# A change to a kernel

A Trainium2 kernel in raw Bass. Each change is traced through the code before it is run; then its result is given, and at the end why.

## The inputs

From the reference program:

~~~python
D_MODEL = 1024
BATCH = 1
SEQ = 1024
DEPTH = 2
DEC_BATCH = 8
DEC_SEQ = 8
PAST_LEN = 8192
PAGE_SIZE = 128
GLA_HEADS = 4
GLA_DK = 32
GLA_DV = 64
GLA_WIDTH = GLA_HEADS * GLA_DV
GLA_LOWRANK = 16
GLA_GATE_TAU = 16.0
GLA_CHUNK = 32
LRU_WIDTH = 256
LRU_BLOCKS = 4
LRU_BLOCK_W = LRU_WIDTH // LRU_BLOCKS
CONV_WIDTH = 4
LRU_C = 8.0
MLA_HEADS = 8
MLA_NOPE = 64
MLA_ROPE = 32
MLA_V = 64
MLA_WIDTH = MLA_HEADS * MLA_V
MLA_Q_LORA = 256
MLA_KV_LORA = 128
ROPE_THETA = 10000.0
ATTN_Q_BLOCK = 128
MIX_WIDTH = GLA_WIDTH + LRU_WIDTH + MLA_WIDTH
D_FF = -(-8 * D_MODEL // (3 * 256)) * 256
DEEPNORM_ALPHA = (2.0 * DEPTH) ** 0.25
DEEPNORM_BETA = (8.0 * DEPTH) ** -0.25
IN_SIZES = (GLA_HEADS * GLA_DK, GLA_HEADS * GLA_DK, GLA_WIDTH, GLA_WIDTH, GLA_LOWRANK,
            LRU_WIDTH, LRU_WIDTH, MLA_Q_LORA, MLA_KV_LORA, MLA_ROPE)
IN_COLS = sum(IN_SIZES)
kernel_name = 'hybrid_gla_rglru_mla_deepnorm_adaln_step'
~~~

The reference program's inputs, by name, type and shape:

~~~text
x_prompt: float32 [1, 1024, 1024]
x_sample: float32 [8, 8, 1024]
c_prompt: float32 [1, 1024]
c_sample: float32 [8, 1024]
state_gla: float32 [2, 8, 4, 32, 64]
state_lru: float32 [2, 8, 256]
state_conv: float32 [2, 8, 3, 256]
cache_ckv: float32 [2, 640, 128, 128]
cache_krope: float32 [2, 640, 128, 32]
page_table: int32 [8, 64]
ln_in_g: float32 [1024]
ln_in_b: float32 [1024]
w_ada: float32 [2, 1024, 6144]
b_ada: float32 [2, 6144]
w_in: float32 [2, 1024, 1712]
gla_w_gate: float32 [2, 16, 128]
gla_b_gate: float32 [2, 128]
gla_norm_g: float32 [2, 64]
lru_conv_w: float32 [2, 4, 256]
lru_conv_b: float32 [2, 256]
lru_w_a: float32 [2, 4, 64, 64]
lru_b_a: float32 [2, 256]
lru_w_x: float32 [2, 4, 64, 64]
lru_b_x: float32 [2, 256]
lru_lambda: float32 [2, 256]
mla_q_norm_g: float32 [2, 256]
mla_w_uq: float32 [2, 256, 8, 96]
mla_kv_norm_g: float32 [2, 128]
mla_w_uk: float32 [2, 128, 8, 64]
mla_w_uv: float32 [2, 128, 8, 64]
w_out: float32 [2, 1024, 1024]
ln1_g: float32 [2, 1024]
ln1_b: float32 [2, 1024]
ffn_w_gu: float32 [2, 1024, 5632]
ffn_w_down: float32 [2, 2816, 1024]
ln2_g: float32 [2, 1024]
ln2_b: float32 [2, 1024]
~~~

## The kernel

This version passes the check below. Parts that the changes do not touch are left out, as marked.

~~~python
from contextlib import ExitStack
import numpy as np
import concourse.bass as bass
from concourse import mybir
F32 = mybir.dt.float32
BF16 = mybir.dt.bfloat16
F32R = mybir.dt.float32r
I32 = mybir.dt.int32
ALU = mybir.AluOpType
ACT = mybir.ActivationFunctionType
AX = mybir.AxisListType
P = 128
D = 1024
KD = D // P
DEPTH = 2
assert DEPTH == 2
TP = 1024
SB, ST = 8, 8
# ... lines 19 to 43 left out
CB = LOWRANK + QL + L + ROPE
# ... lines 45 to 47 left out
M_SH1, M_SC1, M_G1, M_SH2, M_SC2, M_G2 = 0, 8, 16, 24, 32, 40
# ... lines 49 to 92 left out
def build(nc, a, out, n_phys):
    ctx = ExitStack()
    with ctx:
# ... lines 96 to 101 left out
        HT = at("hT", o_ht, [P, KD, T])
# ... lines 103 to 108 left out
        ADA = at("adaT", o, [P, 48, 9]); o += up(48 * 36)
        PRM = at("params", o, [P, Q_N]); o += up(Q_N * 4)
        EPS = at("eps", o, [P, 2]); o += up(32)
# ... lines 112 to 117 left out
        RS = at("ln_rstd", o, [P, 2, 1]); o += up(32)
# ... lines 119 to 138 left out
        def bank(i, n=1):
            return PSUM[:, i:i + n, :].rearrange("p b x -> p (b x)")
# ... lines 141 to 144 left out
        def sem(name):
            s = held[-1].enter_context(nc.semaphore(name))
            taken.append(s.num)
            return s
# ... lines 149 to 172 left out
        def bc(ap, n):
            return ap.unsqueeze(len(ap.shape)).to_broadcast(list(ap.shape) + [n])
# ... lines 175 to 186 left out
        def row_norm(name, y_row, g_row, b_row, added, yc):
# ... lines 188 to 206 left out
            def root(act, blk):
                n = rows(LT_ORDER[blk])
                act.wait_ge(st, blk + 1)
                act.activation(SD[0:n, blk % 2, 0:1], MV[0:n, blk % 2, 1:2], ACT.Sqrt, bias=EPS[0:n, 0:1]).then_inc(sq, 1)
            def finish(dve, lk, blk):
                n = rows(LT_ORDER[blk])
                dve.wait_ge(st, blk + 1)
                dve.scalar_tensor_tensor(y_row(blk)[0:n], halves(ln_psum(blk)[0:n]), MV[0:n, blk % 2, 0:1],
                                         halves(g_row[0:n]), ALU.subtract, ALU.mult).then_inc(nm, 1)
# ... lines 216 to 218 left out
                dve.scalar_tensor_tensor(y_row(blk)[0:n], y_row(blk)[0:n], RS[0:n, blk % 2, :], halves(b_row[0:n]),
                                         ALU.mult, ALU.add).then_inc(yc, 1)
# ... lines 221 to 223 left out
        def group_norm(name, zr, g_col, b_col, sh, sc, added, rows_at, back_psum):
            tr, st, sq, rs, nm = (sem(name + x) for x in ("_rows_in_psum", "_mean_var", "_std", "_rstd", "_row_done"))
            tb, ea, ed, xd, pm = (sem(name + x) for x in (
# ... lines 227 to 246 left out
            def back(pe, g, c):
# ... lines 248 to 252 left out
                if c == 4 and g == 2 and late:
                    pe.wait_ge(ea, 8)
                    pe.wait_ge(ed, 8)
# ... lines 256 to 266 left out
            def scale(dve, lk, blk):
# ... lines 268 to 274 left out
            def root(act, blk):
                n = rows(order[blk])
                act.wait_ge(st, blk + 1)
                act.activation(SD[0:n, blk % 2, 0:1], MV[0:n, blk % 2, 1:2], ACT.Sqrt, bias=EPS[0:n, 0:1]).then_inc(sq, 1)
            def norm(act, blk):
# ... lines 280 to 283 left out
                act.activation(zr(blk)[0:n], halves(ln_psum(blk)[0:n]), ACT.Identity, bias=SD[0:n, blk % 2, 1:2],
                               scale=RS[0:n, blk % 2, :]).then_inc(nm, 1)
            def affine(eng, o, i, k, b):
                if eng is nc.scalar:
                    return eng.activation(o, i, ACT.Identity, bias=b, scale=k)
                return eng.tensor_scalar(o, i, k, b, ALU.mult, ALU.add)
# ... lines 290 to 296 left out
            def modulate(eng, par, g, t0, t1, one=None):
                eng.wait_ge(tb, KD * (g + 1))
                eng.wait_ge(xt[par], 4 * g + 4)
                for k in range(par, KD, 2) if one is None else (par + 2 * one,):
                    affine(eng, HT[:, k, t0:t1], XT[:, k, t0:t1], ADA[:, sc + k, 0:1],
                           ADA[:, sh + k, 0:1]).then_inc(md[par], 1)
# ... lines 303 to 305 left out
            def samples(dve):
                hs = HT[:, :, TP:T].rearrange("p c (b t) -> p c b t", b=SB)
                xs = XT[:, :, TP:T].rearrange("p c (b t) -> p c b t", b=SB)
                dve.wait_ge(ea, 4 * with_samples + 4)
                dve.wait_ge(ed, 4 * with_samples + 4)
                dve.tensor_tensor(hs, xs, bc(ADA[:, sc:sc + KD, 1:9], ST), ALU.mult).then_inc(pm, 1)
                dve.wait_ge(pm, 1)
                dve.tensor_tensor(hs, hs, bc(ADA[:, sh:sh + KD, 1:9], ST), ALU.add).then_inc(md[1], 1)
            def kept(eng, g):
                eng.wait_ge(ea, 4 * g + 4)
                eng.wait_ge(ed, 4 * g + 4)
            def rows_read(pe, blk):
                pe.wait_ge(nm, blk + 1)
            def backs_read(pe, g, c):
                pe.wait_ge(ea, 4 * g + c // 2 + 1)
                pe.wait_ge(ed, 4 * g + c // 2 + 1)
            return turn, back, stats, scale, root, norm, keep, modulate, params, samples, kept, rows_read, backs_read, md
        def modulate_prompt(eng, c, sh, sc):
# ... lines 324 to 332 stand in the diff
                xs = XT[:, c, TP:T].rearrange("p (b t) -> p b t", b=SB)
                eng.tensor_tensor(hs, xs, bc(ADA[:, sc + c, 1:9], ST), ALU.mult).then_inc(done, 1)
            eng.wait_ge(done, KD)
            for c in range(KD):
                hs = HT[:, c, TP:T].rearrange("p (b t) -> p b t", b=SB)
                eng.tensor_tensor(hs, hs, bc(ADA[:, sh + c, 1:9], ST), ALU.add).then_inc(done, 1)
        def residual(eng, lk, done, tmp, ps, c, span, gate):
            t0, w = span
            wp = min(t0 + w, TP) - t0
            ins = eng.scalar_tensor_tensor(XT[:, c, t0:t0 + wp], ps[:, 0:wp], ADA[:, gate + c, 0:1],
                                           XT[:, c, t0:t0 + wp], ALU.mult, ALU.add)
            if wp < w:
                tmp = tmp[:, c % 2, :]
                lk(eng.tensor_tensor(tmp.rearrange("p (b t) -> p b t", b=SB),
                                     ps[:, wp:w].rearrange("p (b t) -> p b t", b=SB),
                                     bc(ADA[:, gate + c, 1:9], ST), ALU.mult))
                ins = eng.tensor_tensor(XT[:, c, TP:T], XT[:, c, TP:T], tmp, ALU.add)
# ... lines 350 to 355 left out
        def ada_vectors(eng, done, ps, m_0, m_1):
            eng.tensor_tensor(ADA[:, m_0:m_1], ps[:, m_0 * 9:m_1 * 9].rearrange("p (m n) -> p m n", n=9),
                              bc(PRM[:, Q_ADA + m_0:Q_ADA + m_1], 9), ALU.add).then_inc(done, 1)
            eng.wait_ge(done, 1)
            for m in (M_SC1, M_SC2):
                if not m_0 <= m < m_1:
                    continue
                eng.tensor_scalar(ADA[:, m:m + 8, :], ADA[:, m:m + 8, :], 1.0, 1.0 / ALPHA, ALU.add,
                                  ALU.mult).then_inc(done, 1)
        def of(name, at=None):
            v = a[name] if name in a else out[name]
            names = "abcdefg"[:len(v.shape) - 1]
            return v[bass.ds(layer[0] if at is None else at, 1)].rearrange(f"o {' '.join(names)} -> (o {names[0]}) {' '.join(names[1:])}")
        layer = [None]
        NA1 = 4
        AV1 = at("ada_rows_first", o_ht + 6 * T * 4, [P, NA1, 512])
        o = max(r1 + up(NBLK * D * 4), o_tokb)
        WADA = at("w_ada_first", o, [P, NA1, 4, KD, P]); o += NA1 * 4 * KD * P * 4
        assert o <= end and NA1 * 512 <= 2 * T
# ... lines 375 to 411 left out
        HIN, HIL = at("h_in_hi", o_hi, [P, KD, T]), at("h_in_lo", o_ht, [P, KD, T])
# ... lines 413 to 417 left out
        WBH0 = at("w_in_B_hi_0", o_bh, [P, KB0, CB])
        o_b = o_bh + up(KB0 * CB * 4)
        WBR, WBL = at("w_in_B", o_tokb - KD * CB * 4, [P, KD, CB]), at("w_in_B_lo", o_tokb - KD * CB * 4, [P, KD, CB])
# ... lines 421 to 463 left out
        def stage_in():
# ... lines 465 to 480 left out
                return 1 if kind == "W" else (i + n if kind == "T" else i) % 2
            rank = [sum(reader(x) == reader(g) for x in range(g + 1)) for g in range(len(items))]
            B_END, A_END = NBLK, at_item[("A", NBLK - 1, 0)] + 1
# ... lines 484 to 489 stand in the diff
                "in_h_rounded", "in_h_rest", "w_B_rounded", "w_B_rest", "w_A_rounded", "w_A_rest", "w_T_rounded", "w_T_rest"))
            s_xs, s_wg, s_li, s_out, s_g1, s_z, s_st, s_cv = (sem(x) for x in (
                "residual_stored", "gate_weights_in", "lru_weights_in", "lru_stored", "glrT_ones", "gv_gg_zeroed",
# ... lines 493 to 496 left out
            def wbh(k):
                return WBH0[:, k, :] if k < KB0 else WBH1[:, k - KB0, :]
# ... lines 499 to 504 left out
            with nc.Block() as block:
                @block.sync
                def _(sp):
                    sp.dma_start(WAR, of("w_in_A")).then_inc(s_wa, 16)
                    if layer[0] == 0:
                        sp.dma_start(CST[:, P:C_SEL], a["consts"][:, P:C_SEL]).then_inc(s_rest, 16)
                    sp.dma_start(PRM[:, 0:Q_ADA + M_G1], of("params")[:, 0:Q_ADA + M_G1]).then_inc(s_p, 16)
                    sp.dma_start(PRM[:, Q_ADA + M_G1:Q_ADA + 48],
                                 of("params", ada_row(M_G1))[:, Q_ADA + M_G1:Q_ADA + 48]).then_inc(s_p, 16)
                    sp.dma_start(PRM[:, Q_ADA + 48:Q_N], of("params")[:, Q_ADA + 48:Q_N]).then_inc(s_p, 16)
                    sp.dma_start(XKEPT, XT.rearrange("p k t -> p (k t)")).then_inc(s_xs, 16)
                    sp.wait_ge(s_xs, 16)
                    sp.dma_start(WG[0:LOWRANK], of("gla_w_gate")).then_inc(s_wg, 16)
                    sp.dma_start(WG[LOWRANK:LOWRANK + 1], of("gla_b_gate")).then_inc(s_wg, 16)
                    sp.dma_start(CVS, of("conv_state")).then_inc(s_li, 16)
                    sp.dma_start(WLRU, of("w_lru")).then_inc(s_li, 16)
                    sp.dma_start(H0, of("lru_state")).then_inc(s_li, 16)
                    sp.dma_start(GN, of("gla_norm_g").partition_broadcast(P)).then_inc(s_li, 16)
                    for j in range(NT):
# ... lines 524 to 530 left out
                        sp.dma_start(WTR[j % 3], of("w_in_T")[:, :, i * P:i * P + P]).then_inc(s_wt[j % 3], 16)
                        if j == 0:
                            sp.dma_start(GK, of("mla_kv_norm_g").partition_broadcast(P)).then_inc(s_mg, 16)
                            sp.dma_start(GQ, of("mla_q_norm_g").partition_broadcast(P)).then_inc(s_mg, 16)
                    sp.wait_ge(s_cv, 1)
                    sp.dma_start(of("conv_out"), CVO).then_inc(s_out, 16)
# ... lines 537 to 539 left out
                    sp.dma_start(of("lru_out"), HN).then_inc(s_out, 16)
# ... lines 541 to 546 left out
                def _(pe):
                    def part(g, k):
                        kind, i, n = items[g]
                        first, last = k == 0, k == KD - 1
                        if kind == "T":
                            t0, w = GROUPS[n]
                            return three_passes(pe, bank(g % 8)[:, 0:w], WTH[i % 3][:, k, :], WTL[i % 3][:, k, :],
                                                HIN[:, k, t0:t0 + w], HIL[:, k, t0:t0 + w], first, last)
                        r, t0 = rows(i), i * P
                        wh, wl, w = (WAH[:, k, :], WAL[:, k, :], CA) if kind == "A" else (wbh(k), WBL[:, k, :], CB)
                        return three_passes(pe, bank(g % 8)[0:r, 0:w], HIN[:, k, t0:t0 + r], HIL[:, k, t0:t0 + r],
# ... lines 558 to 576 left out
                        return ins
                    def lru_gate(g, c, k):
                        w, (t0, n) = k // 3, GROUPS[k % 3]
                        pe.wait_ge(s_li, 64)
# ... lines 581 to 588 stand in the diff
                                ins.then_inc(s_mm, 1)
                    for g in range(8, len(items)):
                        kind, i, n = items[g]
                        was_read(pe, g - 8)
# ... lines 593 to 606 left out
                def read(eng, par, g):
                    def put(o, i, scale=None):
                        if scale is not None and par == 0:
                            return eng.mul(o, i, scale)
                        if scale is not None:
                            return eng.tensor_scalar(o, i, scale, None, ALU.mult)
# ... lines 613 to 620 left out
                    else:
# ... lines 622 to 628 left out
                        else:
                            ins = put(LXP[:, i - 2, 3 + t0:3 + t0 + wp], ps[:, 0:wp])
                            if wp < w:
                                ins = put(LXS[:, i - 2, :, 3:3 + ST],
# ... lines 633 to 635 left out
                def _(act):
# ... lines 637 to 640 left out
                    def latent_squares():
# ... lines 642 to 651 left out
                        act.activation(RQ[:, 0], RQ[:, 0], ACT.Sqrt, scale=1.0 / QL, bias=EPS[:, 1:2]).then_inc(s_mr, 1)
# ... lines 653 to 658 left out
                    def log_gates():
# ... lines 660 to 668 left out
                        for x, (b0, b1) in enumerate(GCHUNKS):
                            n, w = gate_rows(x)
                            v = gx[0:n, b0 * P:b0 * P + w]
                            ins = act.activation(v, v, ACT.Exp, scale=-1.0)
                        lk(ins)
                        for x, (b0, b1) in enumerate(GCHUNKS):
                            n, w = gate_rows(x)
                            v = gx[0:n, b0 * P:b0 * P + w]
                            act.activation(v, v, ACT.Ln, bias=1.0).then_inc(s_a, 1)
                        act.activation(SPL[:, 1, :], SPL[:, 0, :], ACT.Ln, bias=1.0).then_inc(s_sp, 1)
# ... lines 679 to 683 left out
                    def sigmoid(g, c, k):
# ... lines 685 to 689 left out
                        act.activation(dst[:, t0:t0 + n], bank(g % 8)[:, 0:n], ACT.Sigmoid,
                                       bias=PRM[:, b + c:b + c + 1]).then_inc(s_ev[0], 1)
                    def recurrence():
                        act.wait_ge(s_cv, 1)
                        for c in range(2):
                            act.wait_ge(s_l, c + 1)
                            act.activation(LA[:, c], LR[:, c], ACT.Exp, scale=-1.0).then_inc(s_la, 1)
# ... lines 697 to 700 left out
                        for c in range(2):
                            act.wait_ge(s_ix, c + 1)
                            act.activation(LV[c], LR[:, c], ACT.Ln, bias=1.0).then_inc(s_ln, 1)
                        for c in range(2):
                            act.wait_ge(s_ln, c + 1)
                            act.activation(LV[c], LV[c], ACT.Exp, scale=-1.0).then_inc(s_lv, 1)
# ... lines 707 to 710 left out
                    def gelu(g, i, n):
                        t0, w = GROUPS[n]
                        act.wait_ge(s_mn, 1)
# ... lines 714 to 720 stand in the diff
                    for k in range(KD):
                        act.copy(WAH[:, k].bitcast(F32R), WAR[:, k]).then_inc(s_ah, 1)
                    for g, (kind, i, n) in enumerate(items):
# ... lines 724 to 747 left out
                def _(dve):
                    def split(j):
                        dve.wait_ge(s_th, j + 1)
                        dve.tensor_tensor(WTL[j % 3].bitcast(F32R), WTR[j % 3], WTH[j % 3],
                                          ALU.subtract).then_inc(s_tl, 1)
                    def kr_rope():
# ... lines 754 to 764 left out
                        dve.tensor_tensor(k1, k1, KRS[:, 0], ALU.subtract)
# ... lines 766 to 777 left out
                    def gate_kept(g, x):
# ... lines 779 to 782 left out
                        dve.scalar_tensor_tensor(gb[0:n, b0 * P:b0 * P + w], bank(g % 8)[0:n, 0:w], 0.0,
                                                 gx[0:n, b0 * P:b0 * P + w], ALU.min, ALU.subtract).then_inc(s_ev[1], 1)
                    def softplus():
                        dve.wait_ge(s_sp, 1)
                        lk(dve.tensor_scalar(SP8, PRM[:, Q_LAM:Q_LAM + 2], -1.0, 0.0, ALU.mult, ALU.max))
                        lk(dve.tensor_tensor(SP8, SP8, SPL[:, 1, :], ALU.add))
                        lk(dve.tensor_scalar(SP8, SP8, LRU_C, None, ALU.mult))
                    def conv(c):
# ... lines 791 to 794 left out
                        for sample in (False, True):
                            y, ys = XC[:, c, 0:TP], XC[:, c, TP:T].rearrange("p (b t) -> p b t", b=SB)
                            for kk in range(4):
                                w = PRM[:, Q_CW + 4 * c + kk:Q_CW + 4 * c + kk + 1]
                                x, xs = LXP[:, c, kk:kk + TP], LXS[:, c, :, kk:kk + ST]
                                o_, i_ = (ys, xs) if sample else (y, x)
                                if kk == 0:
                                    lk(dve.tensor_scalar(o_, i_, w, PRM[:, Q_CB + c:Q_CB + c + 1], ALU.mult, ALU.add))
                                else:
                                    ins = dve.scalar_tensor_tensor(o_, i_, w, o_, ALU.mult, ALU.add)
# ... lines 805 to 814 left out
                    def scan(c):
# ... lines 816 to 822 left out
                        lk(dve.tensor_tensor(us, us, H0[:, c, :], ALU.add))
                        lk(dve.memset(as_, 0.0))
                        dve.tensor_tensor_scan(XC[:, c], an, u, 0.0, ALU.mult, ALU.add).then_inc(s_h, 1)
                        dve.wait_ge(s_h, c + 1)
                        dve.tensor_copy(HN[:, c, 0:1], XC[:, c, TP - 1:TP])
                        ins = dve.tensor_copy(HN[:, c, 1:9], XC[:, c, TP:T].rearrange(
                            "p (b t) -> p b t", b=SB)[:, :, ST - 1])
# ... lines 830 to 839 stand in the diff
                        dve.tensor_tensor(WAL[:, k].bitcast(F32R), WAR[:, k], WAH[:, k], ALU.subtract).then_inc(s_al, 1)
                    for g, (kind, i, n) in enumerate(items):
                        if (kind, i) == ("A", 6):
# ... lines 843 to 847 left out
                        if (kind, i) == ("A", 3):
                            if layer[0] == 0:
# ... lines 850 to 867 left out
                    for b in range(SB if layer[0] == 0 else 0):
                        dve.tensor_scalar(IDX[:, b, 0:NCH], bc(PT[:, b], NCH), float(2 * NCH), None, ALU.mult)
                        lk(dve.tensor_scalar(IDX[:, b, NCH:NCH + 1], PT[:, b:b + 1], 2.0, None, ALU.mult))
                        lk(dve.tensor_tensor(IDX[:, b, :], IDX[:, b, :], IBASE, ALU.add))
# ... lines 872 to 925 left out
        def stage_gla():
# ... lines 927 to 947 left out
            with nc.Block() as block:
                @block.sync
                def _(sp):
                    ada_load(sp, pairs, s_aw, s_aa, NPA, NWA)
                    sp.dma_start(SSC, of("gla_state")).then_inc(s_si, 16)
                    ada_load(sp, pairs, s_aw, s_aa, NWA, len(pairs))
                    sp.wait_ge(s_s, SEQ.index(SMP) + 1)
                    sp.dma_start(of("gla_sample"), SSC).then_inc(s_out, 16)
                    sp.wait_ge(s_s, NBLK)
                    sp.dma_start(of("gla_prompt"), SR[:, 4 * SMP % 12]).then_inc(s_out, 16)
# ... lines 958 to 1066 left out
                def turned(eng, copy, g, done):
# ... lines 1068 to 1070 left out
                    copy(HT[:, c, b0 * P:b0 * P + w], bank(TURN_BANK[g])[:, 0:w]).then_inc(done, 1)
                @block.scalar
                def _(act):
# ... lines 1074 to 1111 left out
                    def rms(i):
# ... lines 1113 to 1115 left out
                        act.activation(v, v, ACT.Sqrt, scale=1.0 / DV, bias=EPS[:, 1:2]).then_inc(s_sq, 1)
# ... lines 1117 to 1139 left out
                def _(dve):
                    lk = chain(dve, "gla_dve")
                    dve.memset(bank(6)[:, 0:256], 0.0).then_inc(s_az, 1)
                    def first(p):
# ... lines 1144 to 1155 left out
                        if blk == SMP:
# ... lines 1157 to 1159 left out
                            dve.tensor_tensor(K2M, K2[0:TS, p % 2, :].unsqueeze(1).to_broadcast([TS, SB, P]),
                                              bc(CST[0:TS, C_RM:C_RM + SB], P), ALU.mult).then_inc(s_k2, 1)
# ... lines 1162 to 1180 left out
                    def states(p):
# ... lines 1182 to 1184 left out
                        if blk == SMP:
# ... lines 1186 to 1188 left out
                            dve.tensor_tensor(SSC, SSC, bank(4).rearrange("p (b v) -> p b v", b=SB),
                                              ALU.add).then_inc(s_s, 1)
# ... lines 1191 to 1203 left out
                    def squares(i):
# ... lines 1205 to 1210 left out
                        dve.tensor_reduce(GS[:, H_GLA * b0:H_GLA * b1], x.rearrange("p b (h v) -> p (b h) v", h=H_GLA),
                                          AX.X, ALU.add).then_inc(s_n, 1)
# ... lines 1213 to 1224 left out
                    for s in range(1, NBLK + 2):
# ... lines 1226 to 1231 left out
                        if s in MIXED_AT:
                            c = MIXED_AT.index(s)
                            dve.tensor_tensor(HT[:, 2 + c], LG[:, c], XC[:, c], ALU.mult).then_inc(s_mx, 1)
# ... lines 1235 to 1273 left out
        NM = at("mla_neg_max", o_small + 1536, [P, 2])
        SUMS = at("mla_sums", o_small + 1568, [P, 4])
        def stage_mla_prompt():
# ... lines 1277 to 1322 left out
            with nc.Block() as block:
                @block.sync
                def _(sp):
                    sp.dma_start(WUK0, of("mla_w_uk")[:, 0:4 * NOPE]).then_inc(s_inw, 16)
                    sp.dma_start(WUK1, of("mla_w_uk")[:, 4 * NOPE:8 * NOPE]).then_inc(s_inw, 16)
                    sp.dma_start(WUV, of("mla_w_uv")).then_inc(s_inv, 16)
                    sp.dma_start(WUQ, of("mla_w_uq")).then_inc(s_inq, 16)
                    kv, kr = TOKB[:, :, B_KV:B_KV + L], KRN
                    sp.dma_start(of("kr_prompt").rearrange("(b p) l -> p b l", p=P), kr[:, 0:SMP]).then_inc(s_out, 16)
                    sp.dma_start(of("kr_sample"), kr[0:TS, SMP, :]).then_inc(s_out, 16)
                    sp.dma_start(of("ckv_prompt").rearrange("(b p) l -> p b l", p=P), kv[:, 0:SMP]).then_inc(s_out, 16)
                    sp.dma_start(of("ckv_sample"), kv[0:TS, SMP, :]).then_inc(s_out, 16)
# ... lines 1335 to 1338 left out
                def _(pool):
# ... lines 1340 to 1346 left out
                    for n, i in enumerate(on_pool):
# ... lines 1348 to 1352 left out
                        pool.tensor_tensor(QT[64:96, s, t0:t0 + w], QT[64:96, s, t0:t0 + w],
                                           RTMP[64:96, 0:w], ALU.add).then_inc(s_rp, 1)
# ... lines 1355 to 1509 left out
                def _(act):
# ... lines 1511 to 1532 left out
                    def scale(i):
# ... lines 1534 to 1542 left out
                    for i in range(NI):
# ... lines 1544 to 1549 left out
                        act.activation(probs(i)[:, 0:nk], bank(2 * (i % 2), 2)[:, 0:nk], ACT.Exp,
                                       bias=NM[:, i % 2:i % 2 + 1], accum_out=SUMS[:, i % 4:i % 4 + 1]).then_inc(s_ex, 1)
# ... lines 1552 to 1564 left out
                def _(dve):
# ... lines 1566 to 1627 left out
                    dve.tensor_tensor(SNEW.rearrange("p b q -> p (b q)"), bank(7)[0:TS, :],
                                      CST[0:TS, C_SM:C_SM + 512], ALU.add).then_inc(s_nc, 1)
# ... lines 1630 to 1653 left out
        NMR = at("dec_neg_max", o, [P, SB, NCH + 1]); o += up(SB * (NCH + 1) * 4)
        MXD = at("dec_max", o, [P, 2, 1]); o += up(8)
        ALR = at("dec_rescale", o, [P, NS]); o += up(NS * 4)
        LSP = at("dec_sum_part", o, [P, NS]); o += up(NS * 4)
# ... lines 1658 to 1673 left out
        def stage_mla_sample():
# ... lines 1675 to 1686 left out
            def v_kept(eng, copy, h, done):
                eng.wait_ge(s_w, h + 1)
                r = 64 * (h % 2)
                copy(HT[r:r + 64, 4 + h // 2, TP:T], bank(V_BANK[h])[r:r + 64, 0:TS]).then_inc(done, 1)
# ... lines 1691 to 1703 left out
            with nc.Block() as block:
                @block.sync
                def _(sp):
                    sp.wait_ge(s_v, NS - 2)
                    sp.wait_ge(s_s, NS - 1)
                    for k in range(NPRE):
                        sp.dma_start(wo(k)[0][:, 0:KD - 1], w_out_rows(k)[:, 0:KD - 1]).then_inc(s_ow[k], 16)
                        if k == 0:
                            sp.wait_ge(s_v, NS - 1)
                            sp.dma_start(WOR[:, 0, KD - 1], of("w_out")[:, 0:NPRE, D - P:D]).then_inc(s_oe, 16)
# ... lines 1714 to 1851 left out
                def _(act):
# ... lines 1853 to 1864 left out
                    for s in range(NS):
# ... lines 1866 to 1870 left out
                        act.activation(ALR[:, s:s + 1], NMR[:, b, c:c + 1], ACT.Exp, scale=-1.0,
                                       bias=NMR[:, b, c + 1:c + 2]).then_inc(s_al, 1)
                        if s >= 2:
                            act.wait_ge(s_t, 2 * (s - 1))
                        act.activation(PD[:, s % 2].rearrange("p y k -> p (y k)"), bank(3, 2), ACT.Exp,
                                       bias=NMR[:, b, c + 1:c + 2], accum_out=LSP[:, s:s + 1]).then_inc(s_ex, 1)
# ... lines 1877 to 1883 left out
                    act.copy(MXH[:, 0].bitcast(F32R), HT[:, 0]).then_inc(s_fr, 1)
# ... lines 1885 to 1891 left out
                def _(dve):
                    lk = chain(dve, "dec_dve")
                    def new_start():
# ... lines 1895 to 1897 left out
                        dve.tensor_tensor(SN2, SNEW, bc(NMR[0:TS, :, 0], TS), ALU.subtract).then_inc(s_nx, 1)
# ... lines 1899 to 1921 left out
                    def accumulate(s):
                        b = s // NCH
                        dve.wait_ge(s_v, s + 1)
                        dve.scalar_tensor_tensor(ACC[:, b, :], ACC[:, b, :], ALR[:, s:s + 1],
                                                 bank(7)[:, (s % 2) * L:(s % 2) * L + L], ALU.mult, ALU.add).then_inc(s_acc, 1)
                        dve.wait_ge(s_acc, s + 1)
                    def rope_rest(s):
# ... lines 1929 to 1931 left out
                        dve.tensor_tensor(R4L[:, s % 2, :].bitcast(F32R), bank((KG * s + KG - 1) % 3), R4H[:, s % 2, :],
                                          ALU.subtract).then_inc(s_rl, 1)
                    new_start()
                    dve.wait_ge(s_qh, 1)
                    dve.tensor_tensor(QRL.bitcast(F32R), QRB, QRH, ALU.subtract).then_inc(s_ql, 1)
# ... lines 1937 to 1955 left out
                    dve.tensor_tensor(HMX[:, 2].rearrange("p (f q) -> p f q", f=2),
                                      HMX[:, 1, 0:64].unsqueeze(1).to_broadcast([SB, 2, 64]),
                                      HMX[:, 0].rearrange("p (f q) -> p f q", f=2), ALU.subtract).then_inc(s_f, 1)
# ... lines 1959 to 1966 left out
                    dve.tensor_tensor(ACC[:, 0:b], ACC[:, 0:b], bc(FND[:, 0, 0:b], L), ALU.mult).then_inc(s_f, 1)
                    accumulate(NS - 1)
                    dve.tensor_tensor(ACC[:, b:SB], ACC[:, b:SB], bc(FND[:, 0, b:SB], L), ALU.mult).then_inc(s_f, 1)
# ... lines 1970 to 2095 left out
        def stage_out_ffn():
# ... lines 2097 to 2127 left out
            with nc.Block() as block:
                @block.sync
                def _(sp):
# ... lines 2131 to 2174 left out
                    if not final:
                        sp.wait_ge(s_pp, 7 * NPAIR)
                        for k in range(KD):
                            sp.dma_start(WBR[:, k], of("w_in_B", layer[0] + 1)[:, k]).then_inc(s_nb, 16)
# ... lines 2179 to 2311 left out
                def _(act):
# ... lines 2313 to 2407 left out
                    for k in range(1, KD):
                        act.copy(MXH[:, k].bitcast(F32R), HT[:, k]).then_inc(s_xh, 1)
# ... lines 2410 to 2470 left out
                def _(dve):
# ... lines 2472 to 2497 left out
                    def form_rest(pb, p):
                        i = ORDER[pb][p]
                        dve.wait_ge(s_fh, 7 * pb + p + 1)
                        dve.tensor_tensor(form_lo(pb, i).bitcast(F32R), form_raw(pb, i), form_hi(pb, i),
                                          ALU.subtract).then_inc(s_fl, 1)
# ... lines 2503 to 2516 left out
                    def w_rest(j, n):
# ... lines 2518 to 2522 left out
                        dve.tensor_tensor(wg(WGL, m, i, n).bitcast(F32R), wg(WGR, m, i, n), WGH[:, r:r + n],
                                          ALU.subtract).then_inc(s_wl, n)
                    def down_rest(q, c):
                        g, n = KD * q + c, PAIRS[q][1] - PAIRS[q][0]
                        dve.wait_ge(s_dh, g + 1)
                        dve.tensor_tensor(WDL[:, g % NW, 0:n].bitcast(F32R), WDR[:, g % NW, 0:n], WDH[:, g % NW, 0:n],
                                          ALU.subtract).then_inc(s_dl, 1)
                    def tail_rest(h):
                        v = slice(4 * h, 4 * h + 4)
                        dve.wait_ge(s_dh, KD * (NQ - 1) + h + 1)
                        dve.tensor_tensor(WLL[:, v].bitcast(F32R), WLR[:, v], WLH[:, v], ALU.subtract).then_inc(s_dl, 1)
                    def act_rest(m, h):
# ... lines 2535 to 2537 left out
                        dve.tensor_tensor(UL[:, f, v].bitcast(F32R), UR[:, f, v], UH[:, f, v],
                                          ALU.subtract).then_inc(s_ul, 1)
                    def acts_rest(m):
# ... lines 2541 to 2543 left out
                        dve.tensor_tensor(UL[:, f, v].bitcast(F32R), UR[:, f, v], UH[:, f, v], ALU.subtract).then_inc(s_ul, 2)
# ... lines 2545 to 2549 left out
                    def step(m, i):
# ... lines 2551 to 2560 left out
                        if i == 1:
# ... lines 2562 to 2564 left out
                            dve.tensor_tensor(u2, p, u1, ALU.add).then_inc(s_u2, 1)
                            if m > m0:
                                acts_rest(m - 1)
                        if i == 2:
                            dve.wait_ge(s_u2, m + 1)
                            dve.tensor_tensor(u3, p, u2, ALU.add).then_inc(s_u3, 1)
                        if i == 3:
                            dve.wait_ge(s_u3, m + 1)
                            dve.tensor_tensor(UTS[:, 2:4, 0:w], p.unsqueeze(1).to_broadcast([P, 2, w]), UTS[:, 1:4:2, 0:w],
                                              ALU.add).then_inc(s_c22, 1)
                        if i == 4:
                            dve.tensor_tensor(u1, p, u1, ALU.add).then_inc(s_c11, 1)
                        if i == 5:
                            dve.wait_ge(s_c22, m + 1)
                            dve.tensor_tensor(u3, p, u3, ALU.add).then_inc(s_c21, 1)
                        if i == 6:
                            dve.wait_ge(s_c22, m + 1)
                            dve.tensor_tensor(u2, p, u2, ALU.add).then_inc(s_c12, 1)
# ... lines 2583 to 2682 left out
                    for k in range(1, KD):
                        dve.wait_ge(s_xh, k)
                        dve.tensor_tensor(MXL[:, k].bitcast(F32R), HT[:, k], MXH[:, k], ALU.subtract).then_inc(s_xl, 1)
                        dve.wait_ge(s_oh, k)
                        dve.tensor_tensor(wo(k)[1].bitcast(F32R), wo(k)[0], wo_hi(k), ALU.subtract).then_inc(s_ol, 1)
# ... lines 2688 to 2748 left out
        def stage_start():
# ... lines 2750 to 2752 left out
            s_w = [sem(f"w_ada_{j}_in") for j in range(NA1)]
# ... lines 2754 to 2756 left out
                "ada_rows_in_psum", "ada_rows_kept", "ada_turned", "ada_ready"))
            st, sq, rs, nm = (sem("ln_in" + x) for x in ("_mean_var", "_std", "_rstd", "_row_done"))
            tb, ea, ed, xd, pm = (sem("ln_in" + x) for x in (
# ... lines 2760 to 2766 stand in the diff
                return sum(kept_by(x) == kept_by(g) for x in range(g + 1))
            N_ACT, N_DVE = (sum(kept_by(g) == x for g in range(len(gg))) for x in range(2))
# ... lines 2769 to 2775 stand in the diff
                eng.wait_ge(tb, g + 1)
                f(XT[:, c, t0:t0 + w], back_bank(g)[:, 0:w], PRM[:, Q_LN1G + c:Q_LN1G + c + 1],
                  PRM[:, Q_LN1B + c:Q_LN1B + c + 1]).then_inc((ea, ed)[kept_by(g)], 1)
            with nc.Block() as block:
                @block.sync
                def _(sp):
# ... lines 2782 to 2788 left out
                    for j in range(NA1):
                        for i, m in enumerate(first_m(j)[0::2]):
                            sp.dma_start(WADA[:, j, 2 * i:2 * i + 2], a["w_ada"][DEPTH - 1, m:m + 2].rearrange(
                                "m p k n -> p m k n")).then_inc(s_w[j], 16)
                    sp.dma_start(PRM[:, Q_ADA:Q_ADA + 48], a["params"][DEPTH - 1, :, Q_ADA:Q_ADA + 48]).then_inc(s_ap, 16)
                    sp.dma_start(IBASE, a["idx_base"]).then_inc(s_pt, 16)
# ... lines 2795 to 2803 stand in the diff
                    act.activation(SROW, CROW, ACT.Silu).then_inc(s_cv, 1)
                    def norm(blk):
                        n = rows(blk)
                        act.wait_ge(rs, blk + 1)
                        act.activation(Z[0:n, blk, :], Z[0:n, blk, :], ACT.Identity, bias=SD[0:n, blk % 2, 1:2],
                                       scale=RS[0:n, blk % 2, :]).then_inc(nm, 1)
                    act.wait_ge(s_eps, 1)
                    for blk in range(NBLK):
                        n = rows(blk)
                        act.wait_ge(st, blk + 1)
                        act.activation(SD[0:n, blk % 2, 0:1], MV[0:n, blk % 2, 1:2], ACT.Sqrt,
                                       bias=EPS[0:n, 0:1]).then_inc(sq, 1)
# ... lines 2816 to 2822 left out
                    for j, (g0, g1) in enumerate(STAGES):
                        for g in range(g0, g1):
                            if kept_by(g) == 0:
                                keep(act, g, lambda o, i, k, b: act.activation(o, i, ACT.Identity, bias=b, scale=k))
                        kept_row(j)
                    act.wait_ge(ea, N_ACT)
# ... lines 2829 to 2837 stand in the diff
                    pe.wait_ge(s_cv, 1)
                    for c in range(KD):
                        ins = pe.transpose(bank(4)[:, c * 9:c * 9 + 9], SROW[:, c * P:c * P + P], CST[0:9, C_ID:C_ID + 9])
                    ins.then_inc(s_cp, 1)
# ... lines 2842 to 2844 left out
                        pe.wait_ge(s_w[j], 32)
                        for k in range(KD):
                            ins = ada_quarter(pe, bank(j).rearrange("p (m n) -> p m n", m=4), WADA[:, j, :, k, :], k)
                        ins.then_inc(s_acc, 1)
# ... lines 2849 to 2856 stand in the diff
                                               CST[0:r_, C_ID:C_ID + r_])
                        ins.then_inc(tb, 1)
                    def rows_turned(j):
                        pe.wait_ge(s_row, j + 1)
# ... lines 2861 to 2876 left out
                def _(dve):
# ... lines 2878 to 2880 left out
                    dve.memset(bank(0, NA1), 0.0).then_inc(s_z, 1)
# ... lines 2882 to 2908 left out
                    for g in range(len(gg)):
                        if kept_by(g) == 1:
                            keep(dve, g, lambda o, i, k, b: dve.tensor_scalar(o, i, k, b, ALU.mult, ALU.add))
                    dve.wait_ge(s_ap, 16)
                    dve.wait_ge(ed, N_DVE)
                    dve.wait_ge(ea, N_ACT)
                    for j in range(NA1):
                        sh, sc = (slice(m, m + 2) for m in first_m(j)[0::2])
                        dve.wait_ge(s_done, j + 1)
                        for m in (sh, sc):
                            x = 2 * (m == sc)
                            ins = dve.tensor_tensor(ADA[:, m], bank(j)[:, x * 9:x * 9 + 18].rearrange(
                                "p (m n) -> p m n", n=9), bc(PRM[:, Q_ADA + m.start:Q_ADA + m.stop], 9), ALU.add)
                        ins.then_inc(s_add, 1)
                        dve.wait_ge(s_add, 2 * j + 1)
                        dve.tensor_scalar(ADA[:, sc], ADA[:, sc], 1.0, 1.0 / ALPHA, ALU.add, ALU.mult).then_inc(s_add, 1)
                        dve.wait_ge(s_add, 2 * j + 2)
                        modulate_prompt(dve, 2 * j + 1, M_SH1, M_SC1)
                        c = slice(2 * j, 2 * j + 2)
# ... lines 2928 to 2935 stand in the diff
            run(stage_in)
            run(stage_gla)
            run(stage_mla_prompt)
            run(stage_mla_sample)
            run(stage_out_ffn)
def kernel(**inputs):
# ... lines 2942 to 2965 left out
    arrays = {
# ... lines 2967 to 2977 left out
        "w_in_B": by_k(np.concatenate([glr, dq, dkv, kr], -1)),
# ... lines 2979 to 3025 left out
~~~

## The check

Each version is built for the chip and then run in the instruction-level simulator with its race detector on. The run must end, and the outputs must be finite and agree with the reference within bounds. A version can fail by a data race, a semaphore race, a deadlock, NaN or inf, wrong values, a read of memory that it has not written, or a refusal by the build. The simulator fills memory that was never written with NaN and refuses most reads of bytes that still belong to an earlier tile. The race detector takes semaphore waits and drains, with what follows from them, as order. Queue order serves between TensorE's matmuls and transposes, except in the row-tile case below; on another engine it does not order a compute instruction's write after an earlier compute instruction's read, whatever the distance. It also counts as data races, when nothing orders them, two engines on one PSUM bank and 32-partition quadrant, reads included; two matmuls from different row tiles of one tiling mode into one bank and quadrant; and two Pool instructions in which different Q7 cores both read or both write the same 16 partitions, the cores being counted from each operand's start partition. A wait on an engine's compute instruction covers its earlier compute instructions. Most reads of SBUF or PSUM bytes last written under another tensor's name are refused, padding included.

## Change 1, to the kernel above

~~~diff
--- before.py
+++ after.py
@@ -324,9 +324,8 @@
             i, o = XT[:, c, 0:TP], HT[:, c, 0:TP]
             s, b = ADA[:, sc + c, 0:1], ADA[:, sh + c, 0:1]
             if eng is nc.scalar or c % 2 == 0:
-                eng.activation(o, i, ACT.Identity, bias=b, scale=s)
-            else:
-                eng.tensor_scalar(o, i, s, b, ALU.mult, ALU.add)
+                return eng.activation(o, i, ACT.Identity, bias=b, scale=s)
+            return eng.tensor_scalar(o, i, s, b, ALU.mult, ALU.add)
         def modulate_samples(eng, done, sh, sc):
             for c in range(KD):
                 hs = HT[:, c, TP:T].rearrange("p (b t) -> p b t", b=SB)
@@ -484,6 +483,7 @@
             def t_end(j):
                 return at_item[("T", j, 2)] + 1
             s_rest = sem("consts_in")
+            k_0 = 1 if layer[0] == 0 else 0
             s_fa = sem("first_pairs_in")
             s_wa, s_wt, s_p = sem("w_in_A_in"), [sem(f"w_in_T_{i}_in") for i in range(3)], sem("params_in")
             s_hh, s_hl, s_bh, s_bl, s_ah, s_al, s_th, s_tl = (sem(x) for x in (
@@ -581,8 +581,9 @@
                         pe.wait_ge(s_xc, c + 1)
                         return pe.matmul(bank(g % 8)[:, 0:n], WLRU[:, w, c, :], XC[:, c, t0:t0 + n], start=True, stop=True)
                     for k in range(KD):
-                        pe.wait_ge(s_hl, k + 1)
-                        pe.wait_ge(s_bl, k + 1)
+                        if k >= k_0:
+                            pe.wait_ge(s_hl, k + 1 - k_0)
+                            pe.wait_ge(s_bl, k + 1 - k_0)
                         for g in range(8):
                             ins = part(g, k)
                             if k == KD - 1:
@@ -714,7 +715,7 @@
                         act.wait_ge(s_mm, g + 1)
                         act.activation(LG[:, TSEQ[i] - 4, t0:t0 + w], bank(g % 8)[:, 0:w],
                                        ACT.Gelu_apprx_tanh).then_inc(s_ev[0], 1)
-                    for k in range(KD):
+                    for k in range(k_0, KD):
                         act.copy(wbh(k).bitcast(F32R), WBR[:, k]).then_inc(s_bh, 1)
                         act.copy(HIN[:, k].bitcast(F32R), HT[:, k]).then_inc(s_hh, 1)
                     act.wait_ge(s_wa, 16)
@@ -830,10 +831,10 @@
                         if c == 1:
                             ins.then_inc(s_hn, 1)
                     lk = chain(dve, "in_dve")
-                    for k in range(KD):
-                        dve.wait_ge(s_bh, k + 1)
+                    for k in range(k_0, KD):
+                        dve.wait_ge(s_bh, k + 1 - k_0)
                         dve.tensor_tensor(WBL[:, k].bitcast(F32R), WBR[:, k], wbh(k), ALU.subtract).then_inc(s_bl, 1)
-                        dve.wait_ge(s_hh, k + 1)
+                        dve.wait_ge(s_hh, k + 1 - k_0)
                         dve.tensor_tensor(HIL[:, k].bitcast(F32R), HT[:, k], HIN[:, k], ALU.subtract).then_inc(s_hl, 1)
                     for k in range(KD):
                         dve.wait_ge(s_ah, k + 1)
@@ -2760,7 +2761,9 @@
                 "_back_in_psum", "_back_act", "_back_dve", "_params", "_modulated"))
             gg = [(c, n) for n in range(3) for c in range(KD)]
             STAGES = [(0, 8), (8, 16), (16, 24)]
-            s_wb = sem("w_in_B_in")
+            s_wb = [sem("w_in_B_0_in"), sem("w_in_B_in")]
+            s_h0, s_w0 = sem("in_h_0_rounded"), sem("w_B_0_rounded")
+            s_m0 = sem("ln_in_h_0")
             def kept_by(g):
                 return 1 if g < 3 else (g + 1) % 2
             def kept_rank(g):
@@ -2769,7 +2772,7 @@
             def first_m(j):
                 return [m + x for m in (M_SH1, M_SC1) for x in (2 * j, 2 * j + 1)]
             def back_bank(g):
-                return bank(5 + g % 3)
+                return bank(4 + g % 4)
             def keep(eng, g, f):
                 c, n = gg[g]
                 t0, w = GROUPS[n]
@@ -2795,9 +2798,10 @@
                     sp.dma_start(PT, a["page_of"]).then_inc(s_pt, 16)
                     sp.wait_ge(tb, len(gg))
                     for k in range(KD):
-                        sp.dma_start(WBR[:, k], of("w_in_B", 0)[:, k]).then_inc(s_wb, 16)
+                        sp.dma_start(WBR[:, k], of("w_in_B", 0)[:, k]).then_inc(s_wb[k > 0], 16)
                     sp.wait_ge(s_pt, 32)
-                    sp.wait_ge(s_wb, 16 * KD)
+                    sp.wait_ge(s_wb[0], 16)
+                    sp.wait_ge(s_wb[1], 16 * (KD - 1))
                 @block.scalar
                 def _(act):
                     act.wait_ge(s_cr, 16)
@@ -2829,9 +2833,16 @@
                     act.wait_ge(ed, N_DVE)
                     for j in range(NA1):
                         if j == NA1 - 1:
+                            act.wait_ge(pm, 2)
+                            act.wait_ge(s_m0, 1)
+                            act.copy(HIN[:, 0].bitcast(F32R), HT[:, 0]).then_inc(s_h0, 1)
                             kept_row(j)
+                            act.wait_ge(s_wb[0], 16)
+                            act.copy(WBH0[:, 0].bitcast(F32R), WBR[:, 0]).then_inc(s_w0, 1)
                         act.wait_ge(s_add, 2 * j + 2)
-                        modulate_prompt(act, 2 * j, M_SH1, M_SC1)
+                        ins = modulate_prompt(act, 2 * j, M_SH1, M_SC1)
+                        if j == 0:
+                            ins.then_inc(s_m0, 1)
                 @block.tensor
                 def _(pe):
                     pe.wait_ge(s_id, 16)
@@ -2849,8 +2860,8 @@
                     def back(g):
                         c, n = gg[g]
                         t0, w = GROUPS[n]
-                        if g >= 3:
-                            pe.wait_ge((ea, ed)[kept_by(g - 3)], kept_rank(g - 3))
+                        if g >= 4:
+                            pe.wait_ge((ea, ed)[kept_by(g - 4)], kept_rank(g - 4))
                         for t in range(t0, t0 + w, P):
                             r_ = min(P, t0 + w - t)
                             ins = pe.transpose(back_bank(g)[:, t - t0:t - t0 + r_], Z[0:r_, t // P, c * P:c * P + P],
@@ -2928,8 +2939,13 @@
                         hs = HT[:, c, TP:T].rearrange("p c (b t) -> p c b t", b=SB)
                         xs = XT[:, c, TP:T].rearrange("p c (b t) -> p c b t", b=SB)
                         dve.tensor_tensor(hs, xs, bc(ADA[:, sc, 1:9], ST), ALU.mult).then_inc(pm, 1)
-                        dve.wait_ge(pm, j + 1)
-                        dve.tensor_tensor(hs, hs, bc(ADA[:, sh, 1:9], ST), ALU.add)
+                        dve.wait_ge(pm, 2 * j + 1)
+                        dve.tensor_tensor(hs, hs, bc(ADA[:, sh, 1:9], ST), ALU.add).then_inc(pm, 1)
+                        if j == NA1 - 2:
+                            dve.wait_ge(s_h0, 1)
+                            dve.tensor_tensor(HIL[:, 0].bitcast(F32R), HT[:, 0], HIN[:, 0], ALU.subtract)
+                    dve.wait_ge(s_w0, 1)
+                    dve.tensor_tensor(WBL[:, 0].bitcast(F32R), WBR[:, 0], WBH0[:, 0], ALU.subtract)
         run(stage_start)
         for i_layer in range(DEPTH):
             layer[0] = i_layer
~~~

### Trace

1. Hunks in order.
- `modulate_prompt` now returns its instruction.
- `stage_in`: `k_0` is 1 for layer 0, else 0.
- PE in `stage_in`: waits on `s_hl`, `s_bl` skipped for k < k_0, otherwise lowered by k_0.
- ACT in `stage_in`: rounding loop starts at k_0 (`s_bh`, `s_hh`).
- DVE in `stage_in`: rest loop starts at k_0, waits lowered.
- `stage_start`: `s_wb` becomes two semaphores; new `s_h0`, `s_w0`, `s_m0`.
- `back_bank` goes from banks 5..7 to banks 4..7.
- SP: chunk 0 of `WBR` on `s_wb[0]`, the other seven on `s_wb[1]`.
- ACT: at j = 3 copies `HT[:, 0]` to `HIN[:, 0]`, and `WBR[:, 0]` to `WBH0[:, 0]`; `s_m0` at j = 0.
- PE `back`: reuse distance 3 becomes 4.
- DVE: `pm` counts two per j; `HIL[:, 0]` at j = 2; `WBL[:, 0]` after the loop.

2. `modulate_prompt`. ACT is called with c = 0, 2, 4, 6 and takes the activation branch. DVE is called with `2 * j + 1`, odd, and takes `tensor_scalar`. Both now return an instruction, so `ins.then_inc(s_m0, 1)` at j = 0 attaches to the chunk 0 activation. Closed.

3. Counts in `stage_in`, layer 0. ACT makes 7 increments of `s_bh` and `s_hh` for k = 1..7. DVE at k = 1 waits for 1, at k = 4 for 4, at k = 7 for 7; it makes 7 increments of `s_bl` and `s_hl`. PE has no wait at k = 0, then waits 1 at k = 1 and 7 at k = 7. Layer 1 has k_0 = 0 and keeps 1..8. Any further wait on these four in the omitted lines cannot be seen; the printed ones balance.

4. What does PE read at k = 0 without a wait? The printed `part` for B items takes `HIN[:, 0]`, `HIL[:, 0]`, `wbh(0)` and `WBL[:, 0]`. `wbh(0)` is `WBH0[:, 0]` whenever KB0 is at least 1, and the new copy writes under that name. The other three are also written under their own names in `stage_start`. The last DVE writes carry no increment, so their order rests on the boundary between the two blocks. The same boundary carried the final unmarked `dve.tensor_tensor(hs, hs, ...)` to the ACT read of `HT` in the passing version, where ACT's rounding loop has no wait in front of it. That read used a DVE result across the boundary, so the boundary covers completion of DVE work. Closed.

5. Are all of `HT[:, 0]`'s 1088 columns ready for the ACT copy? Columns 0..1023 come from ACT's own activation; `act.wait_ge(s_m0, 1)` covers that write. Columns 1024..1087 come from DVE at j = 0, where c = slice(0, 2): the multiply makes `pm` 1, the add makes it 2. `act.wait_ge(pm, 2)` covers it.

6. `pm` on DVE. At j = 0 the wait is 1, after the multiply. At j = 2, four increments precede, the multiply makes 5 and the wait is 5. At j = 3 the wait is 7. Could another increment meet the wait early? Only DVE increments in the printed lines, and value 2j+1 needs the multiply of that j. Closed.

7. `HIL` and `HT` both start at `o_ht`, so the early `HIL[:, 0]` overwrites `HT[:, 0]`. Who still needs it? ACT's copy has finished by `dve.wait_ge(s_h0, 1)`. ACT's chunk 0 write came before that copy under `s_m0`. DVE's own accesses at j = 0 are covered by `dve.wait_ge(pm, 5)`. Later samples touch chunks 6 and 7 only. `AV1` begins at `o_ht + 6 * T * 4`, chunk 6, and is not touched. In `stage_in` ACT and DVE no longer read `HT[:, 0]` in layer 0, so the renamed bytes are not read under the old name there. The subtract is same-address in place, with the same shapes and dtypes as the old k = 0 trip.

8. Does the new wait close a cycle? ACT at j = 2 needs `s_add` 6; DVE posts 5 and 6 before waiting for `s_h0`. ACT then enters j = 3, needs `pm` 2 and `s_m0` 1, both already on their way, and posts `s_h0` before `kept_row(3)`. DVE proceeds to j = 3 and waits `s_done` 4, which needs `kept_row(3)`; ACT does that without waiting for DVE's j = 3. Next ACT waits `s_wb[0]` 16; SP issues that DMA after `tb` reaches 24, and ACT has already required all `ea` and `ed`, so all 24 backs are finished. `s_w0` follows, then ACT waits `s_add` 8, which DVE posts before its own `s_w0` wait. No cycle.

9. The weight pieces. `s_wb[k > 0]` indexes 0 for k = 0 and 1 otherwise: 16 and 112 in all. The Trainium skill's DMA page says only the full count shows that data has landed when DMAs share a semaphore. `s_wb[0]` has one DMA, so 16 means chunk 0 has landed; SP waits for the full 112 on the other. `WBL` shares `WBR`'s address, and DVE overwrites chunk 0 after `s_w0`, which follows ACT's read and carries the DMA wait. The remaining DMAs write other chunks. Closed.

10. Does `HIN[:, 0]` or `WBH0[:, 0]` lie over live data? `o_hi` and `o_bh` are in omitted lines. `Z` has been read by all 24 backs before ACT's last loop, by the `ea` and `ed` waits. `WADA` starts at or above `o_tokb`, and its last quarter is read by the j = 3 product. `WBH0` is written after `kept_row(3)`, while `HIN[:, 0]` is written before it. Whether `HIN[:, 0]` could meet `WADA[:, 3]` needs the left-out addresses and the PE call order; no printed line shows such an overlap.

11. Bank 4. PE first writes 72 columns there by the `SROW` transposes and posts `s_cp`. Then `back(0)`, `back(4)`, ..., `back(20)` write it. Is the reader of the turned conditioning finished before `back(0)`? The copy feeds `ada_quarter`, so PE must await it before the first product; the exact wait and the calling order are in omitted lines (2842 to 2844 and 2861 to 2876). The printed code places the quarter products ahead of `back` but does not decide the calls. Nothing printed contradicts the order.

12. Bank reuse. `back(4)` waits for keep 0, on DVE, rank 1; both use bank 4. `back(7)` waits for keep 3, on ACT (`(3+1) % 2` = 0), rank 1, bank 7. `back(23)` waits for keep 19, ACT, bank 7. Each wait names the previous user of its bank, so no reader meets a PE write there. The ada rows use `bank(j)`, banks 0..3, including DVE's final reads and the memset `bank(0, NA1)`; banks 4..7 do not meet them. A longer distance only removes blocking.

13. Legality: ACT copies and DVE subtracts on full 128-partition SBUF operands with F32R outputs match forms already in `stage_in`. No new allocation is made; four semaphores are added.

14. Weighing: counts, cycles and in-place overwrites close on printed lines. The riskiest new access is DVE's `HIL[:, 0]` over `HT[:, 0]`, closed by `dve.wait_ge(s_h0, 1)`. What remains is a possible data race from omitted addresses or from bank 4's first reader, neither supported by a printed line. The forecast is that the version passes.

Verdict before the run: it passes the check (chance of passing: 81 in 100).

### Result

The version passed the check.

## Why change 1 passed

A near version failed with a data race:

~~~text
RaceCondition: Single-core race (core 0)
READ(hT_50) without proper synchronization with prior op WRITE(hT_50) which is Activation instruction #34, but this READ is only synchronized with Activation instructions through #33.
Prior Instruction I-338 : ACT Activation wait:S[ada_ready]>=2 out=[dt.float32@hT_50_set:[[8704, 128], [1, 1024]]] in=[dt.float32@xT_49_set:[[8704, 128], [1, 1024]], dt.float32@adaT_55_set:[[432, 128], [1, 1]], dt.float32@adaT_55_set+72:[[432, 128], [1, 1]], 0] func=ActivationFunctionType.Identity 
[cut]
~~~

From that version to this one:

~~~diff
--- before.py
+++ after.py
@@ -325,7 +325,6 @@
             s, b = ADA[:, sc + c, 0:1], ADA[:, sh + c, 0:1]
             if eng is nc.scalar or c % 2 == 0:
-                eng.activation(o, i, ACT.Identity, bias=b, scale=s)
-            else:
-                eng.tensor_scalar(o, i, s, b, ALU.mult, ALU.add)
+                return eng.activation(o, i, ACT.Identity, bias=b, scale=s)
+            return eng.tensor_scalar(o, i, s, b, ALU.mult, ALU.add)
         def modulate_samples(eng, done, sh, sc):
             for c in range(KD):
@@ -2765,4 +2764,5 @@
             s_wb = [sem("w_in_B_0_in"), sem("w_in_B_in")]
             s_h0, s_w0 = sem("in_h_0_rounded"), sem("w_B_0_rounded")
+            s_m0 = sem("ln_in_h_0")
             def kept_by(g):
                 return 1 if g < 3 else (g + 1) % 2
@@ -2835,4 +2835,5 @@
                         if j == NA1 - 1:
                             act.wait_ge(pm, 2)
+                            act.wait_ge(s_m0, 1)
                             act.copy(HIN[:, 0].bitcast(F32R), HT[:, 0]).then_inc(s_h0, 1)
                             kept_row(j)
@@ -2840,5 +2841,7 @@
                             act.copy(WBH0[:, 0].bitcast(F32R), WBR[:, 0]).then_inc(s_w0, 1)
                         act.wait_ge(s_add, 2 * j + 2)
-                        modulate_prompt(act, 2 * j, M_SH1, M_SC1)
+                        ins = modulate_prompt(act, 2 * j, M_SH1, M_SC1)
+                        if j == 0:
+                            ins.then_inc(s_m0, 1)
                 @block.tensor
                 def _(pe):
~~~

The place most easily broken is ACT's new read of `HT[:, 0]` in `act.copy(HIN[:, 0].bitcast(F32R), HT[:, 0])`. ACT itself wrote the prompt columns at j = 0. Queue order does not count as completion: by the check's rule only waits and drains order these accesses.

`act.wait_ge(s_m0, 1)`, fed by `ins.then_inc(s_m0, 1)` on the j = 0 activation, supplies that order. `act.wait_ge(pm, 2)` covers DVE's sample columns only.

The near version lacks `s_m0` and has a `modulate_prompt` that returns nothing. Its message names the prior write as I-338, an Activation with `ada_ready` >= 2, 1024 columns, and ADA offsets 0 and 72 = 8 * 9. That is chunk 0 at j = 0. The read was "only synchronized with Activation instructions through #33", one short of #34. The reader is cut off; likely it is the ACT copy, since DVE's later subtract follows `dve.wait_ge(s_h0, 1)`, which covers ACT's earlier work.

On the chip, not run. The Trainium skill's VectorE page measured stale back-to-back reads, for a ScalarE accumulator output too, but says one intervening DVE op removes the DVE case. Here the chunk 2 and chunk 4 activations stand between, so harm is uncertain.

The trace in hindsight. Step 5 decided it: it named `s_m0` for columns 0..1023 and `pm` 2 for 1024..1087, and 1024 + 64 = 1088 agrees with the message's 8704 / 8.

Recounted: `pm` waits 1, 3, 5, 7; `s_wb` 16 and 112; `s_bh` and `s_hh` 7 each in layer 0; `back(23)` and keep 19 both on bank 7; four added semaphores.

Steps 10 and 11 rested on left-out lines: the addresses of `HIN` and `WBH0`, and the first reader of bank 4. Steps 3, 8 and 12 also lean on unseen lines, for further waits, the body of `kept_row` and other bank users. The pass settles these doubts for the simulator only.

To carry over. When work moves forward so that a non-TensorE engine reads what it wrote itself, check for a wait on that write or on a later compute instruction of the same engine, or for a drain; a wait on another engine's part of the same tensor does not by itself cover it.
